# Output projection (w_out): column split of its matmul units and their evacuation by prompt and decode tokens

A Trainium2 kernel in raw Bass, reviewed for correctness before it was run.

## The reference

~~~python
import math
import jax, jax.numpy as jnp
from jax import lax
import numpy as np
D_MODEL = 1024
BATCH = 1
SEQ = 512
DEPTH = 1
DEC_BATCH = 8
DEC_SEQ = 4
PAST_LEN = 2048
PAGE_SIZE = 128
HEAD_DIM = 64
N_HEADS_A = 12
N_HEADS_B = 4
N_HEADS = N_HEADS_A + N_HEADS_B
WIDTH_A = N_HEADS_A * HEAD_DIM
WIDTH_B = N_HEADS_B * HEAD_DIM
DIL_PATTERNS = ((128, 1), (512, 4), (2048, 16))
MAX_WINDOW = 2048
BAND_BLOCK = 128
N_IDX_HEADS = 8
IDX_DIM = 64
TOPK_MAX = 256
Q_BLOCK = 128
N_BUCKETS = 32
REL_MAX_DIST = 2048
D_FF = 2816
D_PLE = 256
PROJ_SIZES = (WIDTH_A, WIDTH_A, WIDTH_A, WIDTH_B, HEAD_DIM, HEAD_DIM, N_IDX_HEADS * IDX_DIM, IDX_DIM, N_IDX_HEADS)
D_PROJ = sum(PROJ_SIZES)
B_ROW = 2 * HEAD_DIM + IDX_DIM
ALPHA = (2 * DEPTH) ** 0.25
BETA = (8 * DEPTH) ** -0.25
LN_EPS = 1e-5
kernel_name = "hymba_dilated_dsa_macaron_decoder_step"
def layer_norm(x, g, b):
    xf = x.astype(jnp.float32)
    mu = xf.mean(-1, keepdims=True)
    var = jnp.square(xf - mu).mean(-1, keepdims=True)
    return ((xf - mu) * lax.rsqrt(var + LN_EPS) * g + b).astype(x.dtype)
def swiglu(x, wi, wo):
    gate, up = jnp.split(x @ wi, 2, axis=-1)
    return (jax.nn.silu(gate) * up) @ wo
def t5_bucket(dist):
    dist = jnp.maximum(dist, 0)
    exact = N_BUCKETS // 2
    scaled = jnp.log(jnp.maximum(dist, 1).astype(jnp.float32) / exact) / math.log(REL_MAX_DIST / exact)
    large = exact + (scaled * (N_BUCKETS - exact)).astype(jnp.int32)
    return jnp.where(dist < exact, dist, jnp.minimum(large, N_BUCKETS - 1))
def pre_mix(x, g, b, wi, wo):
    return layer_norm(ALPHA * x + 0.5 * swiglu(x, wi, wo), g, b)
def project(h, w_in, kidx_g, kidx_b):
    offs = np.cumsum(PROJ_SIZES)[:-1].tolist()
    qa, ka, va, qb, kb, vb, qi, ki, wi = jnp.split(h @ w_in, offs, axis=-1)
    bsz, t = h.shape[:2]
    scale = HEAD_DIM ** -0.5
    qa = qa.reshape(bsz, t, N_HEADS_A, HEAD_DIM) * scale
    ka = ka.reshape(bsz, t, N_HEADS_A, HEAD_DIM)
    va = va.reshape(bsz, t, N_HEADS_A, HEAD_DIM)
    qb = qb.reshape(bsz, t, N_HEADS_B, HEAD_DIM) * scale
    qi = qi.reshape(bsz, t, N_IDX_HEADS, IDX_DIM)
    ki = layer_norm(ki, kidx_g, kidx_b)
    return qa, ka, va, qb, kb, vb, qi, ki, wi
def post_mix(h, o_a, o_b, w_out, g1, b1, g2, b2, wi2, wo2, p, ple_proj, ple_gate):
    bsz, t = h.shape[:2]
    o = jnp.concatenate([o_a.reshape(bsz, t, WIDTH_A), o_b.reshape(bsz, t, WIDTH_B)], -1).astype(h.dtype) @ w_out
    h = layer_norm(ALPHA * h + o, g1, b1)
    h = layer_norm(ALPHA * h + 0.5 * swiglu(h, wi2, wo2), g2, b2)
    return h + (p @ ple_proj) * jax.nn.sigmoid(h @ ple_gate)
def dilated_band_prompt(q, k, v, bias_a, window, dil):
    b, s, h, dh = q.shape
    n = s // dil
    nb = -(-n // BAND_BLOCK)
    pad = nb * BAND_BLOCK - n
    sub_w = window // dil
    def to_sub(a):
        rest = a.shape[2:]
        a = a.reshape(b, n, dil, *rest).swapaxes(1, 2).reshape(b * dil, n, *rest)
        a = jnp.pad(a, ((0, 0), (0, pad)) + ((0, 0),) * len(rest))
        return a.reshape(b * dil, nb, BAND_BLOCK, *rest)
    def from_sub(a):
        rest = a.shape[3:]
        a = a.reshape(b * dil, nb * BAND_BLOCK, *rest)[:, :n]
        return a.reshape(b, dil, n, *rest).swapaxes(1, 2).reshape(b, s, *rest)
    def with_prev(a):
        prev = jnp.pad(a, ((0, 0), (1, 0), (0, 0), (0, 0), (0, 0)))[:, :-1]
        return jnp.concatenate([prev, a], axis=2)
    qs, ks, vs = to_sub(q), with_prev(to_sub(k)), with_prev(to_sub(v))
    i = jnp.arange(BAND_BLOCK)[:, None]
    j = jnp.arange(2 * BAND_BLOCK)[None, :]
    delta = i - j + BAND_BLOCK
    in_band = (delta >= 0) & (delta <= sub_w)
    has_key = (jnp.arange(nb)[:, None, None] > 0) | (j >= BAND_BLOCK)[None]
    valid = in_band[None] & has_key
    bias = bias_a[t5_bucket(delta * dil)].transpose(2, 0, 1)
    logits = jnp.einsum('znqhd,znkhd->znhqk', qs, ks).astype(jnp.float32) + bias[None, None]
    logits = jnp.where(valid[None, :, None], logits, -jnp.inf)
    m = logits.max(-1, keepdims=True)
    pr = jnp.exp(logits - m)
    l = pr.sum(-1, keepdims=True)
    o = jnp.einsum('znhqk,znkhd->znqhd', pr / l, vs.astype(jnp.float32))
    lse = (m + jnp.log(l))[..., 0].swapaxes(2, 3)
    return from_sub(o), from_sub(lse)
def dilated_gather_step(q, k_all, v_all, bias_a, window, dil, w_buf):
    t = q.shape[1]
    steps = jnp.arange(window // dil + 1) * dil
    idx = w_buf + jnp.arange(t)[:, None] - steps[None]
    valid = idx >= 0
    idx_c = jnp.maximum(idx, 0)
    kg, vg = k_all[:, idx_c], v_all[:, idx_c]
    bias = bias_a[t5_bucket(steps)].T
    logits = jnp.einsum('bthd,btjhd->bthj', q, kg).astype(jnp.float32) + bias[None, None]
    logits = jnp.where(valid[None, :, None, :], logits, -jnp.inf)
    m = logits.max(-1, keepdims=True)
    pr = jnp.exp(logits - m)
    l = pr.sum(-1, keepdims=True)
    o = jnp.einsum('bthj,btjhd->bthd', pr / l, vg.astype(jnp.float32))
    return o, (m + jnp.log(l))[..., 0]
def combine_dilations(outs, lses):
    w = jax.nn.softmax(jnp.stack(lses), axis=0)[..., None]
    return (w * jnp.stack(outs)).sum(0)
def indexer_scores(qi, wi, ki):
    s = jax.nn.relu(jnp.einsum('bthd,bsd->bths', qi, ki).astype(jnp.float32))
    return jnp.einsum('bths,bth->bts', s, wi.astype(jnp.float32)) * (IDX_DIM ** -0.5 * N_IDX_HEADS ** -0.5)
def sparse_attend(q, kg, vg, idx, pos_q, bias_b):
    dist = pos_q[None, :, None] - idx
    bias = bias_b[t5_bucket(dist)].transpose(0, 1, 3, 2)
    logits = jnp.einsum('bthd,btkd->bthk', q, kg).astype(jnp.float32) + bias
    logits = jnp.where((dist >= 0)[:, :, None, :], logits, -jnp.inf)
    p = jax.nn.softmax(logits, axis=-1)
    return jnp.einsum('bthk,btkd->bthd', p, vg.astype(jnp.float32))
_row_gather = jax.vmap(lambda a, i: a[i])
def dsa_prompt(qb, kb, vb, qi, wi, ki, bias_b):
    b, s = qb.shape[:2]
    k_sel = min(TOPK_MAX, s // 4)
    nblk = s // Q_BLOCK
    blocks = lambda a: a.reshape(b, nblk, Q_BLOCK, *a.shape[2:]).swapaxes(0, 1)
    key_pos = jnp.arange(s)
    def one_block(args):
        q_blk, qi_blk, wi_blk, start = args
        pos_q = start + jnp.arange(Q_BLOCK)
        score = indexer_scores(qi_blk, wi_blk, ki)
        score = jnp.where(key_pos[None, None, :] <= pos_q[None, :, None], score, -jnp.inf)
        _, idx = lax.top_k(score, k_sel)
        return sparse_attend(q_blk, _row_gather(kb, idx), _row_gather(vb, idx), idx, pos_q, bias_b)
    starts = jnp.arange(nblk, dtype=jnp.int32) * Q_BLOCK
    out = lax.map(one_block, (blocks(qb), blocks(qi), blocks(wi), starts))
    return out.swapaxes(0, 1).reshape(b, s, N_HEADS_B, HEAD_DIM)
def dsa_step(qb, kb, vb, qi, wi, ki, cache_l, page_table, bias_b):
    bd, t = qb.shape[:2]
    past = page_table.shape[1] * PAGE_SIZE
    total = past + t
    k_sel = min(TOPK_MAX, total // 4)
    ki_past = cache_l[page_table, :, 2 * HEAD_DIM:].reshape(bd, past, IDX_DIM)
    ki_all = jnp.concatenate([ki_past.astype(ki.dtype), ki], axis=1)
    pos_q = past + jnp.arange(t)
    score = indexer_scores(qi, wi, ki_all)
    score = jnp.where(jnp.arange(total)[None, None, :] <= pos_q[None, :, None], score, -jnp.inf)
    _, idx = lax.top_k(score, k_sel)
    pidx = jnp.minimum(idx, past - 1)
    phys = _row_gather(page_table, pidx // PAGE_SIZE)
    rows_past = cache_l[phys, pidx % PAGE_SIZE, :2 * HEAD_DIM]
    kv_new = jnp.concatenate([kb, vb], axis=-1)
    rows_new = _row_gather(kv_new, jnp.clip(idx - past, 0, t - 1))
    rows = jnp.where((idx < past)[..., None], rows_past.astype(kv_new.dtype), rows_new)
    return sparse_attend(qb, rows[..., :HEAD_DIM], rows[..., HEAD_DIM:], idx, pos_q, bias_b)
def setup_inputs(seed: int = 0) -> dict:
    key = jax.random.key(seed)
    ks = jax.random.split(key, 24)
    n_pages = PAST_LEN // PAGE_SIZE
    n_used = DEC_BATCH * n_pages
    n_pool = n_used + max(1, n_used // 4)
    w_buf = min(MAX_WINDOW, PAST_LEN)
    nrm = lambda k, shape, scale: jax.random.normal(k, shape, jnp.float32) * scale
    page_table = jax.random.permutation(ks[6], n_pool)[:n_used].reshape(DEC_BATCH, n_pages).astype(jnp.int32)
    return {
        "x_prompt": nrm(ks[0], (BATCH, SEQ, D_MODEL), 1.0),
        "x_sample": nrm(ks[1], (DEC_BATCH, DEC_SEQ, D_MODEL), 1.0),
        "cache_a_kv": nrm(ks[2], (DEPTH, DEC_BATCH, w_buf, 2, N_HEADS_A, HEAD_DIM), 1.0),
        "cache_b": nrm(ks[3], (DEPTH, n_pool, PAGE_SIZE, B_ROW), 1.0),
        "page_table": page_table,
        "p_prompt": nrm(ks[4], (DEPTH, BATCH, SEQ, D_PLE), 1.0),
        "p_sample": nrm(ks[5], (DEPTH, DEC_BATCH, DEC_SEQ, D_PLE), 1.0),
        "ln_g": 1.0 + nrm(ks[7], (DEPTH, 3, D_MODEL), 0.02),
        "ln_b": nrm(ks[8], (DEPTH, 3, D_MODEL), 0.02),
        "ffn1_wi": nrm(ks[9], (DEPTH, D_MODEL, 2 * D_FF), D_MODEL ** -0.5),
        "ffn1_wo": nrm(ks[10], (DEPTH, D_FF, D_MODEL), BETA * D_FF ** -0.5),
        "w_in": nrm(ks[11], (DEPTH, D_MODEL, D_PROJ), D_MODEL ** -0.5),
        "kidx_ln_g": 1.0 + nrm(ks[12], (DEPTH, IDX_DIM), 0.02),
        "kidx_ln_b": nrm(ks[13], (DEPTH, IDX_DIM), 0.02),
        "w_out": nrm(ks[14], (DEPTH, D_MODEL, D_MODEL), BETA * D_MODEL ** -0.5),
        "ffn2_wi": nrm(ks[15], (DEPTH, D_MODEL, 2 * D_FF), D_MODEL ** -0.5),
        "ffn2_wo": nrm(ks[16], (DEPTH, D_FF, D_MODEL), BETA * D_FF ** -0.5),
        "ple_proj": nrm(ks[17], (DEPTH, D_PLE, D_MODEL), D_PLE ** -0.5),
        "ple_gate": nrm(ks[18], (DEPTH, D_MODEL, D_MODEL), D_MODEL ** -0.5),
        "rel_bias": nrm(ks[19], (N_BUCKETS, N_HEADS), 0.5),
    }
def reference(x_prompt, x_sample, cache_a_kv, cache_b, page_table, p_prompt, p_sample,
              ln_g, ln_b, ffn1_wi, ffn1_wo, w_in, kidx_ln_g, kidx_ln_b, w_out,
              ffn2_wi, ffn2_wo, ple_proj, ple_gate, rel_bias):
    bias_a = rel_bias[:, :N_HEADS_A]
    bias_b = rel_bias[:, N_HEADS_A:]
    xp, xs = x_prompt, x_sample
    a_prompt, a_sample, b_prompt, b_sample = [], [], [], []
    for i in range(DEPTH):
        hp = pre_mix(xp, ln_g[i, 0], ln_b[i, 0], ffn1_wi[i], ffn1_wo[i])
        qa, ka, va, qb, kb, vb, qi, ki, wi = project(hp, w_in[i], kidx_ln_g[i], kidx_ln_b[i])
        outs, lses = [], []
        for window, dil in DIL_PATTERNS:
            o, l = dilated_band_prompt(qa, ka, va, bias_a, window, dil)
            outs.append(o)
            lses.append(l)
        o_a = combine_dilations(outs, lses)
        o_b = dsa_prompt(qb, kb, vb, qi, wi, ki, bias_b)
        xp = post_mix(hp, o_a, o_b, w_out[i], ln_g[i, 1], ln_b[i, 1], ln_g[i, 2], ln_b[i, 2],
                      ffn2_wi[i], ffn2_wo[i], p_prompt[i], ple_proj[i], ple_gate[i])
        s = hp.shape[1]
        a_prompt.append(jnp.stack([ka, va], axis=2)[:, s - min(MAX_WINDOW, s):])
        b_prompt.append(jnp.concatenate([kb, vb, ki], axis=-1))
        hs = pre_mix(xs, ln_g[i, 0], ln_b[i, 0], ffn1_wi[i], ffn1_wo[i])
        qa, ka, va, qb, kb, vb, qi, ki, wi = project(hs, w_in[i], kidx_ln_g[i], kidx_ln_b[i])
        t = hs.shape[1]
        buf = cache_a_kv[i]
        w_buf = buf.shape[1]
        kv_all = jnp.concatenate([buf.astype(ka.dtype), jnp.stack([ka, va], axis=2)], axis=1)
        outs, lses = [], []
        for window, dil in DIL_PATTERNS:
            o, l = dilated_gather_step(qa, kv_all[:, :, 0], kv_all[:, :, 1], bias_a, window, dil, w_buf)
            outs.append(o)
            lses.append(l)
        o_a = combine_dilations(outs, lses)
        o_b = dsa_step(qb, kb, vb, qi, wi, ki, cache_b[i], page_table, bias_b)
        xs = post_mix(hs, o_a, o_b, w_out[i], ln_g[i, 1], ln_b[i, 1], ln_g[i, 2], ln_b[i, 2],
                      ffn2_wi[i], ffn2_wo[i], p_sample[i], ple_proj[i], ple_gate[i])
        a_sample.append(kv_all[:, w_buf + t - min(MAX_WINDOW, w_buf + t):])
        b_sample.append(jnp.concatenate([kb, vb, ki], axis=-1))
    return (xp, xs, jnp.stack(a_prompt), jnp.stack(a_sample), jnp.stack(b_prompt), jnp.stack(b_sample))
_drawn_inputs = setup_inputs
def setup_inputs(seed=0):
    import zlib
    import numpy as np
    out = dict(_drawn_inputs(seed))
    spreads = {}
    factors = {}
    for name, (base, spread) in spreads.items():
        noise = np.random.default_rng([zlib.crc32(name.encode()), seed]).standard_normal(out[name].shape)
        drawn = base * np.exp(spread * noise) if base else spread * noise
        out[name] = __import__('jax').numpy.asarray(drawn.astype(out[name].dtype))
    for name, factor in factors.items():
        out[name] = (out[name] * factor).astype(out[name].dtype)
    return out
~~~

## The kernel before

This version passed the check below.

Parts that the change does not touch are left out, as marked.

~~~python
from contextlib import ExitStack
from math import log
import concourse.bass as bass
import numpy as np
from concourse import mybir
F32 = mybir.dt.float32
F32R = mybir.dt.float32r
I32 = mybir.dt.int32
ACT = mybir.ActivationFunctionType
ALU = mybir.AluOpType
AX = mybir.AxisListType
D_MODEL, SEQ, DEC_BATCH, DEC_SEQ, PAST, PAGE = 1024, 512, 8, 4, 2048, 128
HD, HEADS_A, HEADS_B, IDX_HEADS = 64, 12, 4, 8
D_FF, D_PLE, BUCKETS, REL_MAX = 2816, 256, 32, 2048
ROW_B = 3 * HD
WIDTH_A = HEADS_A * HD
ALPHA = 2.0 ** 0.25
LN_EPS = 1e-5
PATTERNS = ((128, 1), (512, 4), (2048, 16))
TOPK_PROMPT, TOPK_DEC = 128, 256
IDX_SCALE = HD ** -0.5 * IDX_HEADS ** -0.5
NEG = -1.0e30
TAKEN = -3.0e38
TAKEN_LIMIT = -2.0e38
PASSED = -1.5e38
PASSED_LIMIT = -1.0e38
NDEC = DEC_BATCH * DEC_SEQ
T = SEQ + NDEC
HALF = T // 2
HALVES = ((0, HALF), (HALF, T))
KD = D_MODEL // 128
KF = D_FF // 128
KP = D_PLE // 128
UNIT_TILES = KF // 2
QB_BLOCKS = SEQ // 128
QUARTER = HALF // 4
PART = 6
PART_SCALE = KD / PART
REST_ON_DVE = (3, 7)
REST_ON_POOL = (0, 1, 2, 4, 5, 6)
PAGES = PAST // PAGE
C_QI, C_IDX, C_KV, C_KA, C_VA, C_QA, C_QB, N_PROJ = 0, 4, 5, 6, 12, 18, 24, 26
KEY_BLOCKS_A, BLK_NEW = 7, 23
CHUNK = 512
CHUNK_COLS = CHUNK + NDEC
CHUNK_AT = (0, 64, 32, 96)
PAIRS = DEC_BATCH // 2
KEY_RING, VALUE_RING = 5, 7
VALUE_SLOTS = (1, 2, 3, 4, 0, 5, 6)
N_VALUE_STEPS = 32
B_PROBS_FROM, B_VALUES_FROM, B_OUT_STEP = 19, 24, 28
KEYS_A = 128 * KEY_BLOCKS_A
ALL_A = KEYS_A + DEC_BATCH * DEC_SEQ
STRIDED_BLOCKS = 3
STAGES = (("wi1", 44, 8), ("wo1", 16, 11), ("w_in", 26, 8), ("w_out", 8, 8),
          ("wi2", 44, 8), ("wo2", 16, 11), ("gate", 8, 10))
FIRST = {}
# ... lines 58 to 61 left out
N_UNITS = _u
STAGE_TILES = {name: tiles for name, _, tiles in STAGES}
RAW_SLOTS, SPLIT_SLOTS = 4, 2
COPY_ROWS = 28
N_COPIES = (PAST - DEC_SEQ) // COPY_ROWS
# ... lines 67 to 83 left out
def build_program(nc, x_t, p_t, cache_a, cache_b, page_table, ln, kidx_g, kidx_b, w, rel_bias,
                  rel_rows, consts, onehots, patterns, mask_new, toeplitz, y_t, kv_a_t, a_sample, kv_b_t, ki_b):
    ctx = ExitStack()
    with ctx:
        SBUF_FROM, SBUF_TO = 16512, 229344
        place = {"at": SBUF_FROM}
        def sb(name, shape, dt=F32, at=None):
            size = int(np.prod(shape[1:])) * 4
            if at is None:
# ... lines 93 to 96 left out
        XH = sb("x_high", [128, KD, T], F32R)
        XL = sb("x_rest", [128, KD, T], F32R)
        RAW = sb("w_raw", [128, RAW_SLOTS, UNIT_TILES, 128])
        split_at = place["at"]
        WH = sb("w_high", [128, SPLIT_SLOTS, UNIT_TILES, 128], F32R)
        WL = sb("w_rest", [128, SPLIT_SLOTS, UNIT_TILES, 128], F32R)
        h_at = place["at"]
        HH = sb("hidden_high", [128, KF, T], F32R)
        HL = sb("hidden_rest", [128, KF, T], F32R)
        h_end = y_at = place["at"]
        Y = sb("y", [128, KD, T])
        CP = sb("consts_sb", [128, 356])
        bias_at = place["at"]
        BIAS_A = sb("bias_a", [128, KEYS_A])
        BIAS_N = sb("bias_a_new", [128, 4, NDEC])
        RELB = sb("rel_b", [128, DEC_BATCH, HEADS_B, 4])
        assert place["at"] - bias_at >= 2 * T * 4
        LN = sb("ln_sb", [128, 6, KD])
        KIDX_GB = sb("kidx_gb", [128, 2, HD])
        ONES = sb("ones", [128, 128])
        PAGE_IDS = sb("page_ids", [1, DEC_BATCH * PAGES], I32)
        SMALL = sb("small", [128, 96])
        e_at = place["at"]
        IDENT = CP[:, 0:128]
        MASK_NEW_IX = CP[0:32, 128:160]
        SEL_HEAD = CP[64:72, 160:288]
        WMASK = CP[:, 288:352].rearrange("p (k c) -> p k c", k=2)
        GROUP_MASK = CP[:, 352:356]
        SG = sb("silu_gate", [128, 2, T], at=y_at)
        HF = sb("hidden", [128, 2, T], at=y_at + 2 * T * 4)
        P_RAW = sb("p_raw", [128, KP, T], at=y_at + 4 * T * 4)
        SUM = sb("sum_acc", [128, T], at=e_at)
        PH = sb("p_high", [128, KP, T], F32R, at=e_at + T * 4)
        PL = sb("p_rest", [128, KP, T], F32R, at=e_at + 3 * T * 4)
        table_at = h_at + (KF + 10) * T * 4
        assert table_at + 25088 <= h_end
        OH = sb("onehots_sb", [128, 24, 128], at=table_at)
        TP = sb("toeplitz_sb", [34, 640], at=table_at + 12288)
        RELC = sb("rel_sb", [34, 16], at=table_at + 16384)
        RELREP = sb("rel_rep", [128, 16], at=table_at + 16512)
        RELA = sb("rel_a", [128, 4, 4, 2, 4], at=table_at + 16640)
        LNC = sb("patterns_sb", [4, 1024], at=table_at + 20480)
        MNEW = sb("mask_new_sb", [128, 4, NDEC], at=table_at + 24576)
        REV = sb("rev_sb", [16, 640], at=e_at + 4096)
        STAT = sb("stat", [128, 2, QUARTER], at=e_at + 5 * T * 4)
# ... lines 142 to 147 left out
        SQ_RING = [sb("squares_first", [128, 2, T], at=e_at + T * 4), SQ1, sb("squares_last", [128, 2, T], at=bias_at)]
        SPREAD = [sb("rstd_first", [128, T], at=e_at + T * 4), sb("rstd_mid", [128, T], at=sq1_at + KD * T * 4),
                  sb("rstd_last", [128, T], at=bias_at)]
        PROJ = sb("proj", [128, N_PROJ, T], at=h_at)
        vp_at = h_at + N_PROJ * T * 4
        VP = sb("v_prompt", [128, QB_BLOCKS, WIDTH_A], at=vp_at)
        wk_at = vp_at + QB_BLOCKS * WIDTH_A * 4
        TOE = sb("bias_toeplitz", [128, 4, SEQ], at=wk_at)
        PTS = sb("probs_t", [128, 2, 2, SEQ], at=wk_at + 8192)
        KIT = sb("kidx_t", [128, T], at=wk_at + 14336)
        MSK = sb("topk_work", [128, 3, SEQ], at=wk_at + 16512)
        TM = sb("bias_masked", [128, 2, SEQ], at=wk_at + 22656)
        assert wk_at + 22656 + 4096 <= h_end
        LP = [sb(f"logits{i}", [128, SEQ], at=split_at + 3 * WIDTH_A * 4 + 2048 * i) for i in range(6)]
        LP += [sb(f"logits{6 + i}", [128, SEQ], at=e_at + 2208 + 2176 * i) for i in range(2)]
        KI0 = sb("kidx_wi_tok", [128, 5, 72], at=wk_at + 22656)
        KIN = sb("kidx_norm", [128, 5, 128], at=wk_at + 22656 + 1440)
        RL = sb("idx_relu", [128, 2, SEQ], at=wk_at + 10240)
        KIPT = sb("kidx_pages_t", [128, 2, 4, 128], at=wk_at + 4096)
        RLD = sb("idx_relu_dec", [128, 2, 2, 128], at=wk_at + 8192)
        KNEW = sb("k_a_new_tok", [NDEC, WIDTH_A], at=y_at)
        VNEW = sb("v_a_new_tok", [NDEC, WIDTH_A], at=y_at + 3072)
        QIB = sb("q_idx_blocks", [128, 4, 64], at=y_at + 6144)
        WB = sb("w_idx_blocks", [128, 2, 32], at=y_at + 7168)
        PG = sb("idx_pages_ring", [128, 4, DEC_BATCH, HD], at=y_at + 7680)
        OT = sb("attn_out_t", [128, KD, T], at=y_at)
        OH_ = sb("attn_out_high", [128, KD, T], F32R, at=h_at)
        OL_ = sb("attn_out_rest", [128, KD, T], F32R, at=h_at + KD * T * 4)
        SC = sb("idx_scores", [128, CHUNK_COLS + 8], at=e_at)
        SCW = sb("idx_scores_left", [128, CHUNK_COLS], at=e_at + 2208)
        TOP = sb("topk_lists", [128, TOPK_DEC], at=e_at + 4384)
        MGA = sb("topk_merge_a", [128, TOPK_DEC], at=e_at + 5408)
        MGB = sb("topk_merge_b", [128, TOPK_DEC], at=e_at + 6432)
# ... lines 181 to 183 left out
        AR = sb("cache_a_ring", [128, VALUE_RING, WIDTH_A], at=split_at)
        KTA = sb("k_a_t", [128, 2, WIDTH_A], at=split_at + KEY_RING * WIDTH_A * 4)
        KTB = sb("k_b_t", [128, 2, 512], at=e_at + 2208)
        assert split_at + VALUE_RING * WIDTH_A * 4 <= h_at
        raw_at = SBUF_FROM + 2 * KD * T * 4
        QA = sb("q_a_blocks", [128, 6, DEC_BATCH, 32], at=raw_at)
        VBT = sb("kv_b_tok", [128, QB_BLOCKS, 128], at=raw_at + 6144)
        PTA = sb("probs_a_t", [128, 2, 8, 128], at=raw_at)
        VBN = sb("kv_b_new_tok", [NDEC, 128], at=raw_at + 8192)
        QBLKB = sb("q_b_blocks", [128, 4, 32], at=raw_at + 9600)
        KNT = sb("k_a_new_t", [128, 6, NDEC], at=raw_at + 10112)
        OHB = sb("onehots_b", [128, 17, 128], at=raw_at + 11264)
        PTB = sb("probs_b_t", [128, 17, 128], at=raw_at + 11264)
        TOPC = sb("topk_consts", [128, 384], at=raw_at + 19968)
        SEL_QUERY, RANK = TOPC[:, 0:128], TOPC[:, 128:384]
        assert raw_at + 19968 + 1536 <= split_at
        KVP = sb("kv_b_pages", [128, 2, DEC_BATCH * PAGES, HD], at=h_at)
        STA = sb("logits_a", [128, 4, ALL_A], at=h_at + 65536)
        STB = sb("logits_b", [128, PAST + NDEC], at=h_at + 65536 + 14848)
        OA = sb("out_a", [128, 384], at=h_at + 65536 + 23168)
        OB = sb("out_b", [128, 128], at=h_at + 65536 + 26240)
        VN2 = sb("v_a_new", [NDEC, WIDTH_A], at=h_at + 65536 + 26752)
        assert h_at + 65536 + 26752 + 3072 <= h_end
        SM_MINS, SM_MIN, SM_DEN, SM_BMAX, SM_BSUM = 64, 76, 80, 84, 90
        SM_TOP, SM_LEFT = 0, 50
        BANK = [ctx.enter_context(nc.psum_tensor(f"bank{i}", [128, 512], F32)) for i in range(8)]
        REV_COPIES = 64
        REV_DRAM = nc.dram_tensor("rev_bias", [16, REV_COPIES, 640], F32, kind="Internal").ap()
        TOE_IN = 16 * (128 // REV_COPIES)
# ... lines 213 to 226 left out
        S = {n: ctx.enter_context(nc.semaphore(n)) for n in names}
        raw_loaded = [ctx.enter_context(nc.semaphore(f"raw_loaded{i}")) for i in range(RAW_SLOTS)]
        toe_in = [ctx.enter_context(nc.semaphore(f"toe_in{i}")) for i in range(4)]
        ar_in = [ctx.enter_context(nc.semaphore(f"ar_in{i}")) for i in range(VALUE_RING)]
        pg_in = [ctx.enter_context(nc.semaphore(f"pg_in{i}")) for i in range(4)]
        pg_in_pool = [ctx.enter_context(nc.semaphore(f"pg_in_pool{i}")) for i in range(4)]
        kv_in = [ctx.enter_context(nc.semaphore(f"kv_in{i}")) for i in range(8)]
        x_in = [ctx.enter_context(nc.semaphore(f"x_in{i}")) for i in range(KD)]
        y_out = [ctx.enter_context(nc.semaphore(f"y_out{i}")) for i in range(2)]
        DEV = [BANK[6 + h][:, HALF + 2 * QUARTER:HALF + 3 * QUARTER] for h in range(2)]
        block = ctx.enter_context(nc.Block())
        UP_ITERS = KF // 2
        SCORE_BANK = [BANK[0], BANK[1], BANK[6], BANK[7]]
        N_STEPS = 2 * (HEADS_A + HEADS_B)
        THIRD = [FIRST[name] + 2 for name in ("w_in", "wi2", "gate")]
        def is_third(u0, i, j):
            return isinstance(i, int) and u0 + 4 * i + j in THIRD
        def high_part(u0, i, j):
            return WH3[:, 0] if is_third(u0, i, j) else WH[:, (u0 + j) % 2]
        def rest_part(u0, i, j):
            return WL3[:, 0] if is_third(u0, i, j) else WL[:, (u0 + j) % 2]
        def raw_slot(u0, j):
            return (u0 + j) % RAW_SLOTS
        def rest_done(which, h, k):
            if k in REST_ON_DVE:
                return S["x_ready_d"], 4 * which + 2 * h + REST_ON_DVE.index(k) + 1
            return S["x_ready"], KD + 12 * which + 6 * h + REST_ON_POOL.index(k) + 1
        def square_slot(which, m):
            return SQ_RING[which][:, m if which == 1 else m % 2, :]
        def half(t, k, n):
            a, b = HALVES[n]
            return t[:, k, a:b]
        TR_IN_SLOTS = 9
        TR_AT = {18: (0, 1), 19: (2, 3), 20: (4, 5), 21: (6, 7), 22: (8,)}
        def tr_bank(g):
            return BANK[5 + 2 * (g % 2)] if g < TR_IN_SLOTS else BANK[4 + 2 * (g - TR_IN_SLOTS)]
        def tr_copies(g):
            bank = tr_bank(g)
            if g < 6:
                return [(VP[:, :, :].rearrange("p a n -> p (a n)")[:, 512 * g:512 * g + 512], bank[:, :])]
            if g == 6:
                return [(KNEW[:, 0:512], bank[0:32, :])]
            if g == 7:
                return [(KNEW[:, 512:768], bank[0:32, 0:256]), (VNEW[:, 0:256], bank[0:32, 256:512])]
            if g == 8:
                return [(VNEW[:, 256:768], bank[0:32, :])]
            if g == 9:
                return [(VBT[:, :, :].rearrange("p a n -> p (a n)"), bank[:, :])]
            return [(VBN[:, 0:HD], bank[0:32, HD:128]), (VBN[:, HD:128], bank[0:32, HD:128])]
        IDX_FROM, KIW_AFTER, KIT_AT, PAIRS_FROM = 7, 5, 9, 10
        SP_PAGES, N_PAIRS = 4, 12
        PROMPT_ROUNDS = {13: 3, 14: 3, 15: 3, 16: 4, 17: 4, 18: 4, 19: 4, 20: 4, 21: 4, 22: 4, 23: 4, 24: 4, 25: 3}
        CAUSAL_AT = (13, 15, 17)
# ... lines 280 to 313 left out
        KEY_LOADS = [len(range(slot, 56, KEY_RING)) if slot < KEY_RING else 0 for slot in range(VALUE_RING)]
# ... lines 315 to 322 left out
        def _(sp):
# ... lines 324 to 328 left out
            def load_unit(name, i, j, free=True):
# ... lines 330 to 333 left out
                sp.dma_start(RAW[:, slot, 0:n_tiles, :],
                             w[name][bass.ds(i * 4 + j, 1)].rearrange("o p t n -> (o p) t n")
                             ).then_inc(raw_loaded[slot], 16)
            def load_stage(name, first, iters, copies=0, copy0=0):
                with sp.Fori(first, iters) as i:
                    for j in range(4):
# ... lines 340 to 389 left out
            for b in range(DEC_BATCH):
                for kv, t in ((0, KNEW), (1, VNEW)):
                    sp.dma_start(a_sample[b, PAST - DEC_SEQ:PAST, kv * WIDTH_A:(kv + 1) * WIDTH_A],
                                 t[4 * b:4 * b + 4, :]).then_inc(S["new_rows_out"], 16)
            sp.wait_ge(S["unit_used"], FIRST["w_out"])
            def cache_rows(n, kv):
                b, k = n // 14 * 2 + n % 2, n // 2 % 7
# ... lines 397 to 456 left out
        def _(pool):
            def rest(name, i, j):
# ... lines 459 to 461 left out
                nc.gpsimd.tensor_tensor(rest_part(u0, i, j)[:, 0:tiles, :], RAW[:, slot, 0:tiles, :],
                                        high_part(u0, i, j)[:, 0:tiles, :].bitcast(F32), ALU.subtract
                                        ).then_inc(S["lo_ready"], 1)
            def rests(name, first, iters):
                with pool.Fori(first, iters) as i:
                    for j in range(4):
# ... lines 468 to 479 left out
            def add_square(which, m):
# ... lines 481 to 485 left out
                else:
                    pool.wait_ge(S["sq_added"], 6 * (which // 2) + m - 1)
                    first = SUM[:]
                nc.gpsimd.tensor_tensor(SUM[:], first, square_slot(which, m), ALU.add).then_inc(S["sq_added"], 1)
            def x_rests(which, h, chunks=REST_ON_POOL):
                for k in chunks:
# ... lines 492 to 543 left out
            def mask_bias(q, i, h2):
# ... lines 545 to 553 left out
                nc.gpsimd.tensor_tensor(TM[:, h2, 0:nk], TOE[:, h % 4, SEQ - nk:SEQ],
                                        MSK[:, i - 1, 0:nk], ALU.add).then_inc(S["tm_done"], 1)
            for q in range(6):
                pool.wait_ge(S["logits_done"], 8 * (q + 1))
# ... lines 558 to 594 left out
        def _(act):
            def high(u0, i, j, tiles):
                slot = raw_slot(u0, j)
                act.wait_ge(raw_loaded[slot], (i + (u0 + j) // 4) * 16 + 16)
                if is_third(u0, i, j):
                    act.wait_ge(S["unit_used"], u0 + 4 * i + j - 2)
                elif not (isinstance(i, int) and u0 + 4 * i + j < 2):
                    act.wait_ge(S["unit_used"], u0 + i * 4 + j - 1)
                nc.scalar.activation(high_part(u0, i, j)[:, 0:tiles, :], RAW[:, slot, 0:tiles, :], ACT.Copy
                                     ).then_inc(S["hi_ready"], 1)
# ... lines 605 to 608 left out
            def up_stage(which):
                name = ("wi1", "wi2")[which]
                u0 = FIRST[name]
                def pair(i, split):
                    for s in range(2):
                        for j in (2 * s + 2, 2 * s + 3):
                            split(i, j)
                        if not (isinstance(i, int) and i == 0 and which == 0):
                            act.wait_ge(S["h_done"], 22 * which + i * 2 + s - 1)
                        act.wait_ge(S["unit_used"], u0 + i * 4 + 2 * s + 1)
                        for n in range(2):
                            last = nc.scalar.activation(half(SG, s, n), BANK[4 * s + n][:, 0:HALF], ACT.Silu)
# ... lines 621 to 634 left out
            def square_last(which, h):
# ... lines 636 to 638 left out
                a, b = HALVES[h]
                nc.scalar.activation(square_slot(which, 7)[:, a:b], half(Y, 7, h), ACT.Square).then_inc(S["sq_last"], 1)
            def deviation(which, h):
                act.wait_ge(S["var_sb"], 2 * which + h + 1)
                nc.scalar.activation(DEV[h], DEV[h], ACT.Sqrt).then_inc(S["std_sb"], 1)
            def affine(which, h, k):
# ... lines 645 to 651 left out
                act.wait_ge(S["xn_done"], n)
                nc.scalar.activation(half(XH, k, h), half(Y, k, h), ACT.Copy).then_inc(S["xh_ln"], 1)
            def down_stage(which):
                u0, nxt = FIRST[("wo1", "w_out", "wo2")[which]], FIRST[("w_in", "wi2", "gate")[which]]
# ... lines 656 to 700 left out
            def project(c):
                u0 = FIRST["w_in"]
                if 0 < c < N_PROJ - 2:
                    high(u0, (c + 2) // 4, (c + 2) % 4, 8)
                act.wait_ge(S["unit_used"], u0 + c + 1)
                nc.scalar.activation(PROJ[:, c, 0:HALF], BANK[2 * (c % 2)][:, 0:HALF], ACT.Copy,
                                     scale=HD ** -0.5 if c >= C_QA else 1.0).then_inc(S["proj_a"], 1)
# ... lines 708 to 822 left out
            for m in range(KD):
                if 0 < m < KD - 2:
                    high_of(FIRST["gate"] + m + 2)
                s = m % 2
                act.wait_ge(S["unit_used"], FIRST["gate"] + m + 1)
                if m >= 2:
                    act.wait_ge(S["y_final"], m - 1)
# ... lines 830 to 833 left out
        def _(dve):
# ... lines 835 to 859 left out
            def up_stage(which):
                u0 = FIRST[("wi1", "wi2")[which]]
                def hidden(i):
                    for s in range(2):
                        done = i * 2 + (22 * which + s + 1)
                        c = i * 2 + s
                        dve.wait_ge(S["silu_done"], done)
                        dve.wait_ge(S["unit_used"], u0 + i * 4 + 2 * s + 2)
                        for n in range(2):
                            last = v.scalar_tensor_tensor(half(HF, s, n), half(SG, s, n), 0.5,
                                                          BANK[4 * s + 2 + n][:, 0:HALF], ALU.mult, ALU.mult)
                        last.then_inc(S["h_done"], 1)
                        dve.wait_ge(S["h_done"], done)
                        v.tensor_copy(HH[:, bass.ds(c, 1), :], HF[:, s:s + 1, :]).then_inc(S["hh_done"], 1)
                        dve.wait_ge(S["hh_done"], done)
                        v.tensor_tensor(HL[:, bass.ds(c, 1), :], HF[:, s:s + 1, :],
                                        HH[:, bass.ds(c, 1), :].bitcast(F32), ALU.subtract
                                        ).then_inc(S["hl_done"], 1)
                if which == 0:
                    hidden(0)
                    keep_tables()
                with dve.Fori(1 - which, UP_ITERS) as i:
                    hidden(i)
            def evacuate(which, m):
                u0, per = FIRST[("wo1", "w_out", "wo2")[which]], (2, 1, 2)[which]
                dve.wait_ge(S["unit_used"], u0 + per * (m + 1))
                for n in range(2):
                    last = v.scalar_tensor_tensor(half(Y, m, n), half(Y, m, n), ALPHA, BANK[2 * (m % 2) + n][:, 0:HALF],
                                                  ALU.mult, ALU.add)
                return last
            def part_sum(which):
                for m in range(PART):
                    dve.wait_ge(S["pre_done"], KD * which + m + 1)
                    evacuate(which, m).then_inc(S["y_part"], 1)
                    dve.wait_ge(S["y_part"], PART * which + m + 1)
                    for n, (a, b) in enumerate(HALVES):
                        acc = BANK[6 + n][:, 0:HALF]
                        if m == 1:
                            last = v.tensor_tensor(acc, half(Y, 0, n), half(Y, 1, n), ALU.add)
                        elif m > 1:
                            last = v.tensor_tensor(SUM[:, a:b] if m == PART - 1 else acc, acc, half(Y, m, n), ALU.add)
                    if m == PART - 1:
                        last.then_inc(S["sum_done"], 1)
                    elif m:
                        own.done(last)
            def centre(which):
                dve.wait_ge(S["mean_ps"], which + 1)
                dve.wait_ge(S["pre_done"], KD * which + KD)
                for m in (6, 7):
                    for n in range(2):
                        last = v.scalar_tensor_tensor(half(Y, m, n), BANK[4 + n][:, 0:HALF], -PART_SCALE / ALPHA,
                                                      half(Y, m, n), ALU.mult, ALU.add)
                own.done(last)
                for m in range(PART):
                    for n in range(2):
                        last = v.scalar_tensor_tensor(half(Y, m, n), BANK[4 + n][:, 0:HALF], -PART_SCALE,
                                                      half(Y, m, n), ALU.mult, ALU.add)
                    last.then_inc(S["centred"], 1)
                evacuate(which, 6).then_inc(S["centred"], 1)
            def evacuate_last(which, h):
                if h == 0:
                    dve.wait_ge(S["last_half"], which + 1)
                else:
                    dve.wait_ge(S["unit_used"], FIRST[("w_in", "wi2", "gate")[which]])
                v.scalar_tensor_tensor(half(Y, 7, h), half(Y, 7, h), ALPHA, BANK[2 + h][:, 0:HALF], ALU.mult, ALU.add
                                       ).then_inc(S["y_last"], 1)
# ... lines 926 to 933 left out
            def inverse(which, h):
# ... lines 935 to 937 left out
                v.tensor_tensor(SPREAD[which][:, a:b].rearrange("p (g t) -> p g t", g=4), spread(DEV[h], 1, 4),
                                spread(GROUP_MASK, 2, QUARTER), ALU.mult).then_inc(S["rsm_done"], 1)
            def recentre(which, h, k):
                v.tensor_tensor(half(Y, k, h), half(Y, k, h), BANK[4 + h][:, 0:HALF], ALU.subtract
                                ).then_inc(S["recentred"], 1)
            def scale(which, h, k):
                if k == 0:
                    dve.wait_ge(S["r_ps"], 2 * which + h + 1)
                dve.wait_ge(S["recentred"], 2 * KD * which + KD * h + k + 1)
                v.tensor_tensor(half(Y, k, h), half(Y, k, h), BANK[6 + h][:, 0:HALF], ALU.mult).then_inc(S["zed"], 1)
            def x_rest(which, h, k):
                dve.wait_ge(S["xh_ln"], 2 * KD * which + KD * h + k + 1)
# ... lines 950 to 1001 left out
            def project(c):
                dve.wait_ge(S["unit_used"], FIRST["w_in"] + c + 1)
                v.tensor_scalar_mul(PROJ[:, c, HALF:T], BANK[2 * (c % 2) + 1][:, 0:HALF],
                                    HD ** -0.5 if c >= C_QA else 1.0).then_inc(S["proj_d"], 1)
# ... lines 1006 to 1024 left out
            dve.wait_ge(S["wsel_ps"], 1)
            v.tensor_tensor(WB[:], spread(BANK[7][:, 0:32], 1, 2), WMASK, ALU.mult).then_inc(S["wsel_done"], 1)
            for k in range(5):
                last = v.bn_stats(SMALL[:, 16 + 6 * k:22 + 6 * k], KI0[:, k, 0:HD])
# ... lines 1029 to 1158 left out
            take_out(7)
            def list_rounds(first, last):
                if first == 0:
                    own.done(v.tensor_copy(SCW[:], SC[:, 0:CHUNK_COLS]))
# ... lines 1163 to 1184 left out
            def left_per_chunk():
# ... lines 1186 to 1210 left out
                own.done(v.scalar_tensor_tensor(TOP[:], MGA[:], -2.0 * PASSED, TOP[:], ALU.mult, ALU.min))
            def mark_rounds(first, last):
                for r in range(first, last):
                    own.done(v.match_replace(SC[:], TOP[:, 8 * r:8 * r + 8], SC[:], PASSED))
            for a in range(4):
# ... lines 1216 to 1221 left out
                elif a == 2:
                    mark_rounds(0, 32)
                    v.tensor_scalar(SC[:], SC[:], PASSED_LIMIT, NEG, ALU.is_ge, ALU.mult).then_inc(S["topk_dec_done"], 1)
                dve.wait_ge(S["ka_sc"], 15 * (a + 1))
                lo_bank, hi_bank = BANK[4 + 2 * (a % 2)], BANK[5 + 2 * (a % 2)]
# ... lines 1227 to 1328 left out
            v.tensor_tensor(PL[:], P_RAW[:], PH[:].bitcast(F32), ALU.subtract).then_inc(S["p_split"], 1)
            down_stage(2)
            for m in range(KD):
                s = m % 2
                dve.wait_ge(S["gate_sig"], m + 1)
                if m >= 2:
                    dve.wait_ge(y_out[s], 16 * (m // 2))
                for n in range(2):
                    last = v.tensor_tensor(half(HF, s, n), half(SG, s, n), BANK[4 + 2 * s + n][:, 0:HALF], ALU.mult)
                own.done(last)
                own.done(v.tensor_tensor(HF[:, s, :], HF[:, s, :], XH[:, m, :].bitcast(F32), ALU.add))
                v.tensor_tensor(HF[:, s, :], HF[:, s, :], XL[:, m, :].bitcast(F32), ALU.add).then_inc(S["y_final"], 1)
        @block.tensor
        def _(pe):
            mm = nc.tensor.matmul
            def tile(banks, weights, j, xh, xl, start, stop):
                wh, wl = weights[0][:, j, :], weights[1][:, j, :]
                for n in range(2):
                    mm(banks[n][:, 0:HALF], wh, xh[n], start=start, stop=False)
                for n in range(2):
                    mm(banks[n][:, 0:HALF], wh, xl[n], start=False, stop=False)
                for n in range(2):
                    last = mm(banks[n][:, 0:HALF], wl, xh[n], start=False, stop=stop)
                return last
            def unit(u0, i, j, banks, high, low, k0, count, first, last_tile, ready=None, between=None):
                weights = high_part(u0, i, j), rest_part(u0, i, j)
                pe.wait_ge(S["lo_ready"], u0 + i * 4 + j + 1)
                for t in range(count):
                    if ready is not None:
                        pe.wait_ge(S["x_ready"], ready + t + 1)
                    k = k0 + t
                    last = tile(banks, weights, t, [half(high, k, n) for n in range(2)], [half(low, k, n) for n in range(2)],
                                first and t == 0, last_tile and t == count - 1)
                    if between is not None and t < count - 1:
                        between(t)
                return last
            def up_stage(which):
                u0 = FIRST[("wi1", "wi2")[which]]
                def pair(i, ready=None, tables=False):
                    for s in range(2):
                        if not (isinstance(i, int) and i == 0 and which == 0):
                            pe.wait_ge(S["h_done"], 22 * which + i * 2 + s - 1)
                        if tables and s == 1:
                            pe.wait_ge(S["tables_out"], 1)
                        for j in (2 * s, 2 * s + 1):
                            if isinstance(i, int) and i == 0 and which == 1 and s == 0:
                                continue
                            banks = BANK[4 * s + 2 * (j % 2):4 * s + 2 * (j % 2) + 2]
                            unit(u0, i, j, banks, XH, XL, 0, KD, True, True, ready if j == 0 else None
                                 ).then_inc(S["unit_used"], 1)
                            if tables and j == 0:
                                bias_tables()
                pair(0, ready=0 if which == 0 else None)
                if which == 0:
                    pair(1, tables=True)
                with pe.Fori(2 - which, UP_ITERS) as i:
                    pair(i)
            def tile_half(bank, s, j, xh, xl, start, stop):
                wh, wl = WH[:, s, j, :], WL[:, s, j, :]
                mm(bank[:, 0:HALF], wh, xh, start=start, stop=False)
                mm(bank[:, 0:HALF], wh, xl, start=False, stop=False)
# ... lines 1390 to 1397 left out
            def stats(which, h):
# ... lines 1399 to 1417 left out
                pe.wait_ge(S["sq_last"], 2 * which + h + 1)
                quarters(HALF, square_slot(which, 7), False, True).then_inc(S["stat_ps"], 1)
            def spread_rstd(which, h):
                pe.wait_ge(S["rsm_done"], 2 * which + h + 1)
                a, b = HALVES[h]
                mm(BANK[6 + h][:, 0:HALF], ONES[:], SPREAD[which][:, a:b], start=True, stop=True).then_inc(S["r_ps"], 1)
            def last_chunk(which, high, low):
                u0, parts, tiles = ((FIRST["wo1"] + 14, 2, UNIT_TILES), (FIRST["w_out"] + 7, 1, KD),
                                    (FIRST["wo2"] + 14, 2, UNIT_TILES))[which]
                pe.wait_ge(S["y_part"], PART * which + 6)
                for h in range(2):
                    for part in range(parts):
# ... lines 1430 to 1439 left out
                        if h == 1:
                            last.then_inc(S["unit_used"], 1)
                    if h == 0:
                        last.then_inc(S["last_half"], 1)
# ... lines 1444 to 1446 left out
            def first_units(which):
# ... lines 1448 to 1465 left out
                for k in range(KD):
                    pe.wait_ge(*rest_done(which, 1, k))
                    for u in range(2):
                        last = product(1, u, k)
                        if k == KD - 1 and which != 2:
                            last.then_inc(S["unit_used"], 1)
                if which == 2:
                    for u in range(2):
                        embed(u0, u).then_inc(S["unit_used"], 1)
            def embed(u0, m):
                s = m % 2
# ... lines 1477 to 1480 left out
            def down_stage(which):
# ... lines 1482 to 1486 left out
                def pair(i):
                    for s in range(2):
                        if not isinstance(i, int):
                            pe.wait_ge(S["y_part"], PART * which + i * 2 + s - 1)
                        for part in range(2):
                            unit(u0, i, 2 * s + part, BANK[2 * s:2 * s + 2], HH, HL, UNIT_TILES * part, UNIT_TILES,
                                 part == 0, part == 1,
                                 between=wait_last if isinstance(i, int) and s == 0 and part == 1 else None
                                 ).then_inc(S["unit_used"], 1)
                pair(0)
                with pe.Fori(1, 3) as i:
                    pair(i)
                pe.wait_ge(S["y_part"], PART * which + 5)
                for part in range(2):
                    unit(u0, 3, part, BANK[0:2], HH, HL, UNIT_TILES * part, UNIT_TILES, part == 0, part == 1
                         ).then_inc(S["unit_used"], 1)
                    if part == 0:
                        part_mean(which)
                last_chunk(which, HH, HL)
            def bias_tables():
# ... lines 1507 to 1512 left out
                for bank, c0, c1 in ((BANK[4], 0, 512), (BANK[5], 512, KEYS_A)):
                    mm(bank[:, 0:c1 - c0], rela, OH[:].rearrange("p k n -> p (k n)")[:, c0:c1], start=True, stop=False)
                    mm(bank[:, 0:c1 - c0], LNC[:, KEYS_A:1024], LNC[:, c0:c1], start=False, stop=True)
                mm(BANK[5][:, 384:416], rela, OH[:, BLK_NEW, 0:32], start=True, stop=True).then_inc(S["tables_ps"], 1)
            up_stage(0)
            down_stage(0)
            first_units(0)
            def project(c, between=None):
                if c >= 2:
                    pe.wait_ge(S["proj_a"], c - 1)
                    pe.wait_ge(S["proj_d"], c - 1)
                unit(FIRST["w_in"], c // 4, c % 4, BANK[2 * (c % 2):2 * (c % 2) + 2], XH, XL, 0, KD, True, True,
                     None, between).then_inc(S["unit_used"], 1)
            tr = nc.tensor.transpose
            for c in range(2, KIW_AFTER + 1):
# ... lines 1528 to 1533 left out
            last.then_inc(S["kiw_ps"], 1)
            mm(BANK[7][:, 0:32], SEL_HEAD, PROJ[64:72, C_IDX, SEQ:T], start=True, stop=True).then_inc(S["wsel_ps"], 1)
            project(KIW_AFTER + 1)
            def index_keys():
# ... lines 1538 to 1605 left out
            for c in range(IDX_FROM, N_PROJ):
# ... lines 1607 to 1616 left out
                for t in TR_AT.get(c, ()):
                    token_major(t)
                def between(t):
                    if t == 3 and pairs:
                        index_pair(pairs[1])
# ... lines 1622 to 1841 left out
                if v == B_OUT_STEP:
                    pe.wait_ge(S["ob_sb"], 1)
                    pe.wait_ge(S["kb_sb"], PAGES)
                    tr(BANK[3][:, 0:128], OB[:], IDENT).then_inc(S["ob_t"], 1)
            out_transposes_a(3)
            u0 = FIRST["w_out"]
            pe.wait_ge(S["o_ready"], KD + 1)
            def mean_between(t):
                if t == 3:
                    part_mean(1)
            for m in range(7):
                s = m % 2
                if m >= 2:
                    pe.wait_ge(S["y_part"], PART + m - 1)
                unit(u0, m // 4, m % 4, BANK[2 * s:2 * s + 2], OH_, OL_, 0, KD, True, True,
                     between=mean_between if m == 6 else None).then_inc(S["unit_used"], 1)
            last_chunk(1, OH_, OL_)
            first_units(1)
            up_stage(1)
            down_stage(2)
            first_units(2)
            u0 = FIRST["gate"]
            for m in range(2, KD):
                s = m % 2
                pe.wait_ge(S["y_final"], m - 1)
                unit(u0, 0, m, BANK[2 * s:2 * s + 2], XH, XL, 0, KD, True, True)
                embed(u0, m).then_inc(S["unit_used"], 1)
def bucket(d):
    d = np.maximum(d, 0)
    exact = BUCKETS // 2
    scaled = np.log(np.maximum(d, 1) / exact) / log(REL_MAX / exact)
    large = exact + np.floor(scaled * (BUCKETS - exact) + 1e-9).astype(int)
    return np.where(d < exact, d, np.minimum(large, BUCKETS - 1))
def log_count(d):
    count = sum(((d >= 0) & (d <= window) & (d % dil == 0)).astype(int) for window, dil in PATTERNS)
    return np.where(count > 0, np.log(np.maximum(count, 1)), NEG)
def shape_constants():
    p = np.arange(128)
# ... lines 1880 to 1917 left out
def kernel(x_prompt, x_sample, cache_a_kv, cache_b, page_table, p_prompt, p_sample, ln_g, ln_b,
# ... lines 1919 to 1922 left out
    def features(a, b, chunks):
        both = np.concatenate([np.asarray(a).reshape(SEQ, -1), np.asarray(b).reshape(NDEC, -1)])
        return np.ascontiguousarray(both.T.reshape(chunks, 128, T).transpose(1, 0, 2))
    def units(a, tiles, count, parts=1):
        a = np.asarray(a).reshape(parts, tiles, 128, count, 128)
        return a.transpose(3, 0, 2, 1, 4).reshape(count * parts, 128, tiles, 128)
# ... lines 1929 to 1971 left out
    ins = {name: nc.dram_tensor("in_" + name, a.shape, mybir.dt.from_np(a.dtype), kind="ExternalInput").ap()
           for name, a in arrays.items()}
    res = {name: nc.dram_tensor("out_" + name, shape, F32, kind="ExternalOutput").ap() for name, shape in outs.items()}
# ... lines 1975 to 1987 left out
~~~

## The change

The attention output projection processes its 544 token columns as 512 prompt columns and 32 decode columns, instead of two halves of 272. A helper `kind` and the widths `KINDS` are threaded through `unit` and `tile` for the first seven feature chunks of that stage. The vector engine's `evacuate` takes the same split for that stage. Every other stage, and the eighth chunk of this one, keeps the half split, so the layer norm that follows sees the same `Y`.

~~~diff
--- before.py
+++ after.py
@@ -255,8 +255,11 @@
             return SQ_RING[which][:, m if which == 1 else m % 2, :]
         def half(t, k, n):
             a, b = HALVES[n]
             return t[:, k, a:b]
+        def kind(t, k, n):
+            return t[:, k, 0:SEQ] if n == 0 else t[:, k, SEQ:T]
+        KINDS = (SEQ, NDEC)
         TR_IN_SLOTS = 9
         TR_AT = {18: (0, 1), 19: (2, 3), 20: (4, 5), 21: (6, 7), 22: (8,)}
         def tr_bank(g):
             return BANK[5 + 2 * (g % 2)] if g < TR_IN_SLOTS else BANK[4 + 2 * (g - TR_IN_SLOTS)]
@@ -882,11 +885,12 @@
                     hidden(i)
             def evacuate(which, m):
                 u0, per = FIRST[("wo1", "w_out", "wo2")[which]], (2, 1, 2)[which]
                 dve.wait_ge(S["unit_used"], u0 + per * (m + 1))
+                split, cols = (kind, KINDS) if which == 1 else (half, (HALF, HALF))
                 for n in range(2):
-                    last = v.scalar_tensor_tensor(half(Y, m, n), half(Y, m, n), ALPHA, BANK[2 * (m % 2) + n][:, 0:HALF],
-                                                  ALU.mult, ALU.add)
+                    last = v.scalar_tensor_tensor(split(Y, m, n), split(Y, m, n), ALPHA,
+                                                  BANK[2 * (m % 2) + n][:, 0:cols[n]], ALU.mult, ALU.add)
                 return last
             def part_sum(which):
                 for m in range(PART):
                     dve.wait_ge(S["pre_done"], KD * which + m + 1)
@@ -1340,26 +1344,28 @@
                 v.tensor_tensor(HF[:, s, :], HF[:, s, :], XL[:, m, :].bitcast(F32), ALU.add).then_inc(S["y_final"], 1)
         @block.tensor
         def _(pe):
             mm = nc.tensor.matmul
-            def tile(banks, weights, j, xh, xl, start, stop):
+            def tile(banks, weights, j, xh, xl, start, stop, cols=(HALF, HALF)):
                 wh, wl = weights[0][:, j, :], weights[1][:, j, :]
                 for n in range(2):
-                    mm(banks[n][:, 0:HALF], wh, xh[n], start=start, stop=False)
+                    mm(banks[n][:, 0:cols[n]], wh, xh[n], start=start, stop=False)
                 for n in range(2):
-                    mm(banks[n][:, 0:HALF], wh, xl[n], start=False, stop=False)
+                    mm(banks[n][:, 0:cols[n]], wh, xl[n], start=False, stop=False)
                 for n in range(2):
-                    last = mm(banks[n][:, 0:HALF], wl, xh[n], start=False, stop=stop)
+                    last = mm(banks[n][:, 0:cols[n]], wl, xh[n], start=False, stop=stop)
                 return last
-            def unit(u0, i, j, banks, high, low, k0, count, first, last_tile, ready=None, between=None):
+            def unit(u0, i, j, banks, high, low, k0, count, first, last_tile, ready=None, between=None,
+                     split=half, cols=(HALF, HALF)):
                 weights = high_part(u0, i, j), rest_part(u0, i, j)
                 pe.wait_ge(S["lo_ready"], u0 + i * 4 + j + 1)
                 for t in range(count):
                     if ready is not None:
                         pe.wait_ge(S["x_ready"], ready + t + 1)
                     k = k0 + t
-                    last = tile(banks, weights, t, [half(high, k, n) for n in range(2)], [half(low, k, n) for n in range(2)],
-                                first and t == 0, last_tile and t == count - 1)
+                    last = tile(banks, weights, t, [split(high, k, n) for n in range(2)],
+                                [split(low, k, n) for n in range(2)],
+                                first and t == 0, last_tile and t == count - 1, cols)
                     if between is not None and t < count - 1:
                         between(t)
                 return last
             def up_stage(which):
@@ -1853,9 +1859,9 @@
                 s = m % 2
                 if m >= 2:
                     pe.wait_ge(S["y_part"], PART + m - 1)
                 unit(u0, m // 4, m % 4, BANK[2 * s:2 * s + 2], OH_, OL_, 0, KD, True, True,
-                     between=mean_between if m == 6 else None).then_inc(S["unit_used"], 1)
+                     between=mean_between if m == 6 else None, split=kind, cols=KINDS).then_inc(S["unit_used"], 1)
             last_chunk(1, OH_, OL_)
             first_units(1)
             up_stage(1)
             down_stage(2)
~~~

## The check

The check is the build for the chip, then a run in the instruction-level simulator with its race detector on. The run must end, and the outputs must be finite and agree with the reference within bounds. The ways it can end:

A. it passes
B. a data race: two accesses to the same memory (SBUF, PSUM or DRAM) that nothing orders, a PSUM bank conflict among them
C. a semaphore race: a wait that different increments can meet, or an increment or clear that is not ordered with a wait and can change what the wait sees
D. deadlock or hang: instructions wait on each other for ever, whether the build finds the cycle, the simulator stops, or the run times out
E. NaN or inf turns up in an output or on the way
F. wrong values: finite, but they differ from the reference by more than the check allows
G. a read of memory that was never written or still holds another tile's data, or an access out of bounds
H. the build refuses the kernel: no space, an operand or instruction that the hardware rules do not allow, or a check of the builder such as low-precision accumulation
I. the chip stops the program with an error

## The review, before the run

**Producer and consumer must agree on the split.** PE uses `split=kind, cols=KINDS` for m = 0..6 only. On DVE, `evacuate` is reached with `which == 1` from `part_sum` (m = 0..5) and from `centre` (m = 6), the same seven chunks. Chunk 7 goes through `last_chunk(1, OH_, OL_)` and `evacuate_last`. Neither was changed, and both use `[:, 0:HALF]` of `BANK[2 + h]`. No chunk is written one way and read the other.

**Shapes.** `kind(t, k, 0)` is 0:512 and `kind(t, k, 1)` is 512:544, which together cover T = 544. The outputs are `[:, 0:512]` and `[:, 0:32]`. 512 fp32 columns are 2048 bytes, exactly one PSUM bank, which is the limit the Trainium skill's PSUM page gives for one matmul. Both widths are even and start on aligned addresses. In `evacuate`, both `Y` operands and the PSUM operand have `cols[n]` columns, and only one input is in PSUM.

**PSUM reuse.** Even m uses banks 0 and 1, odd m uses banks 2 and 3. From m = 2, PE waits on `y_part >= PART + m - 1`, so evacuation of m − 2 is complete. `y_part` is attached to the n = 1 instruction, and the 512-column one precedes it on the same in-order engine. `last_chunk` waits for `PART * which + 6`, so m = 5 has left banks 2 and 3. Chunk 6 sits in banks 0 and 1 while chunk 7 fills 2 and 3. The next stage's first products need the normalised `XH`, so they come after `centre` has read banks 0 and 1.

**Newly touched columns.** Columns 272:512 of banks 0 and 2 are new in this stage. The mean uses banks 4 and 5. The running sum uses banks 6 and 7, and `DEV` also lies in 6 and 7. None overlaps. Earlier attention contents of banks 0 to 3 were evacuated to feed later PE work or `OT`, and PE waits for `o_ready >= KD + 1` before m = 0. Part of that attention code is not shown, so this is the place that deserves the least trust. A reader still active there would already have conflicted at bank level.

**Accumulation flags.** Each bank holds one group. `start` is true on the first matmul into each bank and `stop` on the last. Six matmuls per k tile still alternate between two separate banks. `mean_between` at t = 3 of m = 6 writes banks 4 and 5, not the open group.

**Semaphores.** No increment or wait was added, removed or moved. `unit_used` still rises once per unit, on the final n = 1 matmul. PE completes matmuls in order, so the much shorter 32-column matmul cannot signal ahead of the 512-column one. DVE waits for `u0 + (m + 1)` before reading either bank.

**Y hazards with mixed splits.** In `part_sum`, half 1 (272:544) now spans both evacuation writes. DVE waits for `y_part >= PART * which + m + 1` before the half-wise sums, so both have landed. In `centre`, the half-wise updates of chunks 6 and 7 end with `own.done(last)` before `evacuate(which, 6)` reads 0:512 across the old boundary. `pre_done` is waited for per whole chunk before evacuation, not per half. `centred` sits on the final piece of chunk 6.

**Input readiness.** `OH_` and `OL_` are waited for once, before the loop. The old m = 0 already read all 544 columns at k = 0, so no data is read earlier.

**Python scope.** `half`, `kind` and `KINDS` are defined before the engine blocks. Default arguments keep `project`, `up_stage` and `down_stage` calls unchanged. `cols` is the last positional argument of `tile` and lines up.

**Numerics.** Columns are independent. The same three products accumulate in the same k order, so no result should move beyond rounding. A 32-column float32r matmul may be inefficient, but that is a matter of speed.

A 0.93, B 0.025, C 0.005, D 0.005, E 0.005, F 0.01, G 0.005, H 0.013, I 0.002

Forecast: A.

## The result

The version passed the check. It also gave the right result on a Trainium2 chip.

## Which parts matter

Each of these was run through the same check:

- the change without its part at lines 1857 to 1857 (from `between=mean_between if m == 6 else None).then_inc(S["unit_used"], 1)`) of the kernel before: gave wrong values ("output 0 (1, 512, 1024): relative error 5.597e-01 (under 2e-2 is asked for); farthest at (0, 345, 606): -5.222532749176025 for 2.187535524368286 / output 1 (8, 4, 1024): relative error 8.015e-02 (under 2e-2 is asked for); farthest at (6, 3, 708): -0.10657930374145508 for 0.2996572256088257 / output 2 (1, 1, 512, 2, 12, 64): relative error 8.152e-07 (under 2e-2 is asked for); farthest at (0, 0, 167, 0, 3, 29): -3.274404287338257 for -3.2744140625")

## Why

The change moves a column boundary, and two engines have to move it together. PE now runs `unit(..., split=kind, cols=KINDS)` for m = 0..6 of w_out. DVE's `evacuate` picks `kind, KINDS` when `which == 1`, which covers chunks 0..5 from `part_sum` and chunk 6 from `centre`. These are the same seven chunks. Chunk 7 keeps the half split on both sides: `last_chunk` is unchanged and `evacuate_last` still reads `BANK[2 + h][:, 0:HALF]`.

**The run with a part left out.** Without the `split=kind, cols=KINDS` arguments at the w_out call, PE fills columns 0:272 of each bank with the two halves of the tokens. DVE then reads 0:512 of the first bank and 0:32 of the second. Y columns 0:272 still get their own products. Columns 272:512 get what an earlier use left in the bank. Columns 512:544 get the products of tokens 272:304.

The reported positions fit. The farthest element of output 0 is token 345, which lies between 272 and 511. The farthest element of output 1 is (6, 3), decode token 27 and column 539, which would have received token 299's projection. Output 2, whose keys and values come from the projection before this stage, still agrees to about 8e-07. No semaphore differs in that version, and it failed by value. This run shows that changing `evacuate` without the PE call breaks the result.

**Width.** The wider piece is 512 fp32 columns, or 2048 bytes, which fills one bank exactly. The Trainium skill's page "PSUM — Partial Sum Buffer" sets that as the most one matmul may write. A boundary that gave the wider side even one column more would cross it (not run).

**Bank reuse.** Even m uses banks 0 and 1, odd m banks 2 and 3. PE waits `pe.wait_ge(S["y_part"], PART + m - 1)` from m = 2. With m = 2 that is PART + 1, the increment after chunk 0 was evacuated, and m = 6 needs PART + 5, after chunk 4. The increment hangs on the n = 1 instruction, which DVE issues after the 512-column one. Before chunk 7, `last_chunk` waits for `PART * which + 6`, so chunk 5 has left banks 2 and 3. In the loop, from m = 2, a wait one lower would let PE overwrite a bank before it was read (not run).

**Completion.** `unit_used` is raised by the last matmul of the unit, now a 32-column one. PE completes matmuls in order, so it cannot announce the unit before the 512-column product.

**Mixed boundaries in Y.** `part_sum` adds by halves, and its second half, 272:544, spans both new evacuation writes. The wait `dve.wait_ge(S["y_part"], PART * which + m + 1)` sits between the evacuation and the sums, so both writes have landed. In `centre`, chunks 6 and 7 are updated by halves, then `own.done(last)` comes before `evacuate(which, 6)` reads 0:512 across the old boundary.

**Numerics.** Columns are independent, and the three products still accumulate over k in the same order.

The evidence leaves three things open. The opposite omission, PE on `kind` and DVE on `half`, was not run. What the stale columns held in the failing run is not shown; they were at least finite. Whether the new split is faster is not shown either.

## On a chip

The race detector in the check looks for accesses that nothing orders, a PSUM bank conflict among them, and the version passed it. On the chip, the Trainium skill's page "PSUM — Partial Sum Buffer" says, two engines that meet on one bank and quadrant raise an error without stalling, and data can be corrupted. Here the chip run also gave the right result; beyond that, the protection rests on the waits in the code, `o_ready`, `y_part` and `unit_used` among them.

## The review in hindsight

The forecast was right. The step that decided it was the first one: "Producer and consumer must agree on the split", followed by counting the seven chunks on each engine and finding "No chunk is written one way and read the other." The run with the PE arguments left out confirms that a mismatch here gives wrong values. The review did not say what a mismatch would look like: in that run no wait noticed it, and the symptom was finite wrong values.

It placed the least trust in earlier readers of banks 0 to 3, in attention code that is partly left out. The pass is consistent with its argument that such a reader would already have met PE at bank level. The counts for `y_part`, and the check that the half-wise sums wait for both new evacuation pieces, also hold against the code.

## What to carry to other kernels

When a kernel changes how columns are divided between PSUM banks, list every chunk the matmuls write and every instruction that reads those banks, and check that both use the same boundary for the same chunks. Semaphores that count units or chunks, as here, do not see columns, so a one-sided change can run to the end and give finite wrong values, as the run with one side left out did. Check too that the wider piece still fits one 2 KiB bank, and that later code using the old boundary waits for all pieces of the new one.
